# A change to a kernel

A Trainium2 kernel in raw Bass. Each change is traced through the code before it is run; then its result is given, and at the end why.

## The inputs

From the reference program:

~~~python
D_MODEL = 1024
BATCH = 1
SEQ = 512
DEPTH = 1
N_HEADS = 8
N_KV_HEADS = 2
HEAD_DIM = 64
GQA_GROUP = N_HEADS // N_KV_HEADS
ATTN_DIM = N_HEADS * HEAD_DIM
KV_DIM = N_KV_HEADS * HEAD_DIM
WINDOW = 128
ATTN_BLOCK = 128
ROT_DIM = HEAD_DIM // 4
ROPE_THETA = 500000.0
CONV_DIM = D_MODEL // 2
CONV_WIDTH = 3
SPLIT_SIZES = (ATTN_DIM, KV_DIM, KV_DIM, CONV_DIM, CONV_DIM, CONV_DIM, D_MODEL, D_MODEL)
PROJ_WIDTH = sum(SPLIT_SIZES)
SPLIT_POINTS = tuple(int(v) for v in np.cumsum(SPLIT_SIZES)[:-1])
N_GROUPS = 4
EXPERTS_PER_GROUP = 8
N_EXPERTS = N_GROUPS * EXPERTS_PER_GROUP
TOP_K = 2
D_FF_EXPERT = D_MODEL // 4
MOE_BLOCK = 128
NORM_EPS = 1e-6
MASK_VALUE = -1e30
DEPTH_2 = 2
ROPE_DIM = HEAD_DIM // 4
Q_BLOCK = 128
D_FF = 4 * D_MODEL
A_HEADS = 8
A_NOPE = HEAD_DIM - ROPE_DIM
A_KV_RANK = 256
IDX_HEADS = 8
IDX_DIM = 64
TOPK_MAX = 256
B_HEADS = 8
C_HEADS = 16
C_KV_GROUPS = 2
C_HPG = C_HEADS // C_KV_GROUPS
CMP_LEN = 32
CMP_STRIDE = 16
CMP_HIDDEN = 2 * HEAD_DIM
def setup_inputs(seed=0):
    out = dict(first_inputs(seed))
    for name, value in second_inputs(seed + 1).items():
        if name != "x":
            out[name + "_2"] = value
    return out
def setup_inputs(seed=0):
    import zlib
    import numpy as np
    out = dict(_drawn_inputs(seed))
    spreads = {}
    factors = {'q_norm_g': 6.533,
     'k_norm_g': 6.849,
     'attn_sink': 8.0,
     'b_router_group': 7.468,
     'b_router_expert': 4.617,
     'attn_norm_2': 3.842,
     'a_kv_norm_2': 8.0,
     'a_kidx_norm_2': 6.146,
     'c_b_gate_2': 18.426,
     'c_pe_k_2': 134.875,
     'c_pe_v_2': 188.552,
     'final_norm_2': 22.824,
     'mlp_norm_2': 4.717}
    for name, (base, spread) in spreads.items():
        noise = np.random.default_rng([zlib.crc32(name.encode()), seed]).standard_normal(out[name].shape)
        drawn = base * np.exp(spread * noise) if base else spread * noise
        out[name] = __import__('jax').numpy.asarray(drawn.astype(out[name].dtype))
    for name, factor in factors.items():
        out[name] = (out[name] * factor).astype(out[name].dtype)
    return out
~~~

## The kernel

This version passes the check below. Parts that the changes do not touch are left out, as marked.

~~~python
import concourse.bass as bass
from concourse import mybir
from concourse.alu_op_type import AluOpType as ALU
from contextlib import ExitStack
import numpy as np
F32 = mybir.dt.float32
F32R = mybir.dt.float32r
I32 = mybir.dt.int32
ACT = mybir.ActivationFunctionType
X = mybir.AxisListType.X
P = 128
T = 512
NT = T // P
D = 1024
KD = D // P
# ... lines 16 to 24 left out
PAIRS = E // 2
LATE = PAIRS - 2
# ... lines 27 to 38 left out
AHEAD, MORE_BANKS, PRESPLIT = 2, 16, (82, 86, 90, 94)
# ... lines 40 to 52 left out
for _n, _w in (("ident", P), ("before", P), ("upto", T), ("band", 3 * P), ("causal", T), ("cmp", NT * 32),
# ... lines 54 to 57 left out
GAINS = {"norm1_g": 0, "norm2_g": 8, "attn0": 16, "mlp0": 32, "attn1": 24, "mlp1": 40}
NORMS = tuple(GAINS)
CONVW, CONVB = 48, 60
# ... lines 61 to 67 left out
def constants():
# ... lines 69 to 72 left out
    put("ident", p == j)
    put("before", p < j)
    put("upto", np.concatenate([p <= j, np.ones((P, T - P), bool)], 1))
# ... lines 76 to 98 left out
    steps, job = [], 0
# ... lines 100 to 108 left out
MLP_PIECES = [(kind, e, n) for kind, e, _ in MLP_STEPS
              for n in range(PRODUCTS if kind == "down" and e < LAST else UP_JOBS)]
MLP_PIECE_AT = {piece: i for i, piece in enumerate(MLP_PIECES)}
MLP_FIRST = {(kind, e): first for kind, e, first in MLP_STEPS}
# ... lines 113 to 119 stand in the diff
               ("turn_qi", 4), ("forget", 1), ("bq", 4), ("turn_aq", 4), ("bk", 4),
               ("ao", 3 * NT), ("tail3", NT + KD),
               ("mlp0", MLP_JOBS - NT), ("tail4", NT + KD + 1),
               ("nk", 2 * NT - 1), ("nv", 2 * NT), ("nqa", NT), ("cmpa", 5), ("nqb", 2 * NT), ("cmpb", 2), ("nqc", NT), ("cmpc", 2),
               ("nsa", 8), ("no", 3 * NT), ("tail5", NT + KD), ("mlp1", MLP_JOBS)):
    JOBS[_n], WIDTH[_n] = _at, _w
# ... lines 126 to 130 left out
TAIL = {"wo": 1, "ao": 3, "mlp0": 4, "no": 5}
SPLIT_NORMS = (3, 4, 5)
def job(stage, i):
# ... lines 134 to 141 stand in the diff
    return JOBS[stage] + i if n < 0 else JOBS[f"tail{TAIL[stage]}"] + (0, 1, 2, 5)[n]
# ... lines 143 to 149 stand in the diff
    while n in APART:
        n -= 2
    return n
# ... lines 153 to 156 left out
EARLY = (("cc", "cc", 0), ("cx", "cx", 0), ("cb", "cb", 0), ("ga0", "ga", 0), ("ga1", "ga", 4), ("gc0", "gc0", 0),
# ... lines 158 to 160 left out
def split_pieces():
    pieces = []
    def stage(chunk, k, cuts, name, first, per):
        for n, (c0, c1) in enumerate(cuts):
            pieces.append((chunk, k, c0, c1, job(name, first + per * (n + 1) - 1), start))
    halves = ((0, 256), (256, 512))
    start = 0
    stage("q", KD, halves, "q", 0, NT)
    start = len(pieces)
    for chunk, name, first in EARLY:
        stage(chunk, KD, [(m * P, (m + 1) * P) for m in range(4)], name, first, 1)
# ... lines 172 to 178 left out
    for name in ("ai", "aq", "bv"):
        stage(name, KD, halves, name, 0, NT)
    for l, name in enumerate(("ao", "no")):
        start = len(pieces)
        for c in range(2):
            stage(f"{name}{c}", KD, halves, name, 2 * NT * c, NT)
        for kind, e, first in MLP_STEPS:
            if kind == "up":
                stage(f"up{l}{e}", KD, [(f * P, (f + 1) * P) for f in range(UP_JOBS)], f"mlp{l}", first, 1)
# ... lines 188 to 191 left out
        if l == 0:
            stage("nk", KD, halves, "nk", 0, NT)
            stage("nv", KD, ((0, 192), (192, 304)), "nv", 0, NT)
            for c in range(2):
                stage(f"nq{c}", KD, halves, "nq", 2 * NT * c, NT)
    return pieces
SPLIT = split_pieces()
# ... lines 199 to 224 left out
def weight_plan(w):
    plan = []
    def kview(a):
        return a.rearrange("(k p) n -> p k n", p=P)
    def cols(name, a, c0, c1, last=None):
        plan.append((name, [(0, KD * (c1 - c0), c1 - c0, 0, c1 - c0, kview(a)[:, :, c0:c1])], last))
# ... lines 231 to 237 stand in the diff
        cols(name, w_in, c0, c1, last)
    whole("ap", kview(w["w_attn_proj"][0]), "mergea+7")
    whole("cp", kview(w["w_conv_proj"][0]), "mergec+7")
# ... lines 241 to 244 left out
    plan.append(("ax", [(0, KD * 352, 352, o, o + c1 - c0, kview(ab)[:, :, c0:c1])
                        for o, c0, c1 in ((0, 512, 784), (272, 1296, 1368), (344, 2904, 2912))], "ax"))
# ... lines 247 to 253 left out
    def mlp(l):
        down = kview(w["mlp_w2_2"][l])
        for kind, e, _ in MLP_STEPS:
# ... lines 257 to 262 left out
    for name, c0, c1 in (("nk", 1024, 1536), ("nv", 1536, 1840), ("nq0", 0, 512)):
        cols(name, cw, c0, c1)
    for n, kind in enumerate("kv"):
# ... lines 266 to 276 left out
def build(nc, w, out):
    ctx = ExitStack()
    with ctx:
# ... lines 280 to 287 left out
        def sem(name):
            return ctx.enter_context(nc.semaphore(name))
# ... lines 290 to 300 left out
        vec = sb("vec", [P, 64])
# ... lines 302 to 307 left out
        psO = [ctx.enter_context(nc.psum_tensor(f"psO{i}", [P, 512], F32)) for i in range(2)]
# ... lines 309 to 312 left out
        ident = cst("ident")
        upto = cst("upto")
        ones = upto[:, P:2 * P]
# ... lines 316 to 327 left out
        a1_parts = (("qk", 2560), ("v", NT * 2 * WIDE), ("qT", 2048), ("u", 2056), ("conv", 2048),
                    ("ga", 4096), ("gc", 4096))
# ... lines 330 to 334 left out
        ga = a1["ga"].rearrange("p (m n) -> p m n", m=KD)
# ... lines 336 to 345 left out
        a3_at = {name: sum(n for _, n in a3_parts[:k]) for k, (name, _) in enumerate(a3_parts)}
        a4_parts = (("queries", 4096), ("probs", 1024), ("cmp_scores", 2048), ("more_probs", 1024), ("keys", 4096), ("kv", NT * 776),
# ... lines 348 to 359 left out
        a1_gc = sum(n for _, n in a1_parts[:-1])
# ... lines 361 to 367 left out
        ap_hi = [over(f"ap_hi{i}", [P, KD * P], "big", sum(n for _, n in a1_parts[:4]) + KD * P * i) for i in range(2)]
        wo_hi = [over(f"wo_hi{i}", [P, 2048], "big", sum(n for _, n in a1_parts[:k])) for i, k in enumerate((2, 3))]
        a1_qT = sum(n for _, n in a1_parts[:2])
        band_q = over("band_q", [P, 8, T], "big", a1_qT)
        band_k = over("band_k", [P, 2, 2, T], "big", 0)
        turns = [n for n, _, _ in weight_plan(w) if n != "experts" and n[:-1] not in ("up1", "down1")]
# ... lines 374 to 381 left out
        assert BIG - 2048 >= sum(n for _, n in a3_parts)
# ... lines 383 to 444 left out
        early_in_lo = sem("early_in_lo")
# ... lines 446 to 736 left out
        for name, pieces, _ in plan:
# ... lines 738 to 773 left out
        def copied(eng, n, i=0):
            eng.wait_ge(proj_evacuated[n % 2], i * 5 + (n // 2 + 1))
        def copied_all(eng, name, count):
            for n in range(max(0, count - 2), count):
                copied(eng, JOBS[name] + n)
# ... lines 779 to 783 left out
        def raw_piece(c):
            name, k, c0, c1, _, _ = SPLIT[c]
# ... lines 786 to 814 left out
        def part(parts, c):
            _, k, c0, c1, _, _ = SPLIT[c]
# ... lines 817 to 841 left out
        def piece_used(eng, c):
# ... lines 843 to 845 left out
            if SPLIT_AT["nk"] <= c < SPLIT_AT["nk"] + 2:
                consumed(eng, 0, len(MLP_PIECES) - 4 + 2 * (c - SPLIT_AT["nk"]))
# ... lines 848 to 864 left out
        def _(sp):
# ... lines 866 to 878 left out
            def experts():
# ... lines 880 to 896 left out
                product(sp, job("wo", WIDTH["wo"] - 1))
# ... lines 898 to 941 left out
            for name, pieces, last in plan:
# ... lines 943 to 960 left out
                for piece in pieces:
                    first, words, width, c0, c1, src = piece[0:6]
                    p0, p1 = piece[6] if len(piece) > 6 else (0, P)
                    dst = ring[p0:p1, s, first:first + words].rearrange("p (k n) -> p k n", n=width)[:, :, c0:c1]
                    sp.dma_start(dst, src).then_inc(w_arrived[s], 16)
                held[s] = last_use(name, last)
                if name == f"down0{LAST - 1}":
                    held[spare_slot[0]] = (proj_ready, job("mlp0", MLP_FIRST["down", LAST - 1] + DOWN_JOBS - 1) + 1)
# ... lines 969 to 975 left out
        def _(pool):
# ... lines 977 to 985 left out
            nc.gpsimd.memset(zeros, 0.0).then_inc(zeroed, 1)
            pool.wait_ge(one_ready, 1)
            for t in range(NT):
# ... lines 989 to 994 stand in the diff
                nc.gpsimd.tensor_tensor(conv_lo[:, m, :], conv[:, m, :], conv_hi[:, m, :].bitcast(F32), ALU.subtract)\
                    .then_inc(conv_in_lo, 1)
            for c in range(SPLIT_AT["cp"], SPLIT_AT["ai"]):
# ... lines 998 to 1051 left out
            def layer(l, out):
# ... lines 1053 to 1058 left out
                norm_low(TAIL[out], 0)
                for c in pieces[2:]:
                    split_weight(c)
                if l == 0:
                    split_weight(SPLIT_AT["nk"])
                    norm_low(TAIL["mlp0"], 0)
                    split_weight(SPLIT_AT["nk"] + 1)
# ... lines 1066 to 1084 left out
            for name in ("nk", "nv", "nq0", "nq1"):
                for c in range(2):
                    then_split(SPLIT_AT[name] + c)
                    if name == "nk" and c == 0:
                        product(pool, job("nk", 0))
# ... lines 1090 to 1107 left out
        def _(pe):
            def need(name):
                pe.wait_ge(w_arrived[slot_of[name]], arrived_at[name])
            def begin(n, i=0):
                if n in APART:
                    return bank(n)
                before = before_in_bank(n)
                if before >= 0:
                    copied(pe, before)
                return bank(n)
            def turn(n, sources, i=0):
                o = begin(n, i)
                for c, a in enumerate(sources):
                    k = a.shape[0]
                    ins = pe.transpose(o[:, c * P:c * P + k], a, ident[0:k, 0:k])
                ins.then_inc(proj_ready, 1)
            def token_major(stage, name, width, first=0, before_norm=None):
                need(name)
                s = slot(name)
                for t in range(NT):
                    o = begin(job(stage, first + t))
# ... lines 1129 to 1134 left out
            def feature_major(first, name, some=range(4), between=None):
                need(name)
                s = slot(name)
                for m in some:
                    o = begin(first + m)
# ... lines 1140 to 1146 left out
            def norm_tile(n, t):
                if n == TAIL["mlp0"] and t == 0:
                    pe.wait_ge(sum_taken, KEPT_SUMS)
                for half in range(2):
                    pe.wait_ge(normed, rows_normed(n, t, half))
                    if (n == 0 or n in SPLIT_NORMS) and t == NT - 1:
                        copied(pe, norm_turn(n, 0, half))
                    turn(norm_turn(n, t, half), [norm_rows[n][:, t, (4 * half + k) * P:(4 * half + k + 1) * P] for k in range(4)])
# ... lines 1155 to 1170 left out
            def norm(n):
                for t in range(NT):
                    norm_tile(n, t)
# ... lines 1174 to 1242 left out
            def split_token_major(stage, chunk, first, low, before_norm=None, high=chunks(hT_hi), halves=range(2), after_norm=None, skip=0, rows_in=None, behind=None):
                for half in halves:
                    c = MERGE_AT[chunk, half] if stage == "wo" else SPLIT_AT[chunk] + half
                    wh, wl = piece(c)
                    for t in range(0 if half else skip, NT):
# ... lines 1248 to 1251 left out
                        split_product(job(stage, first + NT * half + t), wh.shape[2],
# ... lines 1253 to 1256 left out
                        if after_norm and not half and t == 0:
                            norm_tile(after_norm, NT - 1)
                        if behind:
                            behind(t)
            def first_merged():
                wh, wl = piece(MERGE_AT["wo0", 0])
                out = [begin(job("wo", t))[:, 0:256] for t in range(2)]
# ... lines 1264 to 1279 left out
            def pair_values(k):
                it = pairs[k]
                o, v = psO[it["bank"] % 2], bv if it["fox"] else vh
# ... lines 1283 to 1306 left out
            def pair_attention():
                for i in range(n_pairs + VALUE_LAG + AHEAD):
# ... lines 1309 to 1311 left out
                    if 0 <= k < n_pairs:
# ... lines 1313 to 1315 left out
                        for b in range(pairs[k]["t"] + 1):
                            ins = pe.transpose(psT[k % 2][:, b * P:(b + 1) * P], pair_probs[k % PROBS][:, b * P:(b + 1) * P], ident)
# ... lines 1318 to 1323 left out
            def first_hidden(first, after, c):
                out = [begin(first + f) for f in range(2)]
                for h in range(2):
                    some = slice(2 * h * P, 2 * (h + 1) * P)
                    for part_of_d in range(2):
# ... lines 1329 to 1338 left out
                        if not h and not part_of_d:
                            norm_tile(after, NT - 1)
            def mlp(l):
                stage = f"mlp{l}"
                for kind, e, first in MLP_STEPS:
                    c = SPLIT_AT.get(f"{kind}{l}{e}")
                    if kind == "up":
                        if not e:
                            first_hidden(job(stage, first), (TAIL["ao"], TAIL["no"])[l], c)
                        for f in range(0 if e else 2, UP_JOBS):
                            wh, wl = piece(c + f)
                            split_product(job(stage, first + f), T,
# ... lines 1351 to 1356 left out
                    else:
                        pe.wait_ge(hidden_lo, (l + 1) * UP_JOBS)
                        pe.wait_ge(hidden_hi, (l + 1) * UP_JOBS)
                        for half in range(2):
                            upper, lower = piece(c + 2 * half), piece(c + 2 * half + 1)
                            for t in range(NT):
                                split_product(job(stage, first + NT * half + t), 512,
                                              [(hid_hi[:, k, t * P:(t + 1) * P], hid_lo[:, k, t * P:(t + 1) * P],
                                                *(w[:, k % 2, :] for w in (lower if k >= 2 else upper))) for k in range(UP_JOBS)])
                                if half and stage in TAIL:
                                    tail(TAIL[stage], t)
            def down_part(l, e, q):
# ... lines 1369 to 1382 left out
                            ins = pe.matmul(KEPT_BANK[q][t][:, :], a[:, k, at], b[:, k, :],
                                            start=(not e and k == 0 and a is hi and b is wh),
                                            stop=(e == LAST - 1 and k == 1 and a is lo))
                if q in KEPT:
# ... lines 1387 to 1406 stand in the diff
            for name, stage, first in EARLY[:-2]:
                split_feature_major(JOBS[stage] + first, name, hT_hi_early)
            pe.wait_ge(early_in_moved, KD)
            split_feature_major(JOBS["gc0"], "gc0", hT_hi)
# ... lines 1411 to 1415 left out
            for j in range(4):
                for t in range(NT):
                    ins = pe.transpose(query_bank(j)[:, t * P:(t + 1) * P], qk[:, t, j * P:(j + 1) * P], ident)
                ins.then_inc(query_turned, 1)
            for g in range(2):
                for t in range(NT):
                    for half in range(2):
                        ins = pe.matmul(query_bank(4 + g)[HD * half:HD * (half + 1), t * P:(t + 1) * P],
                                        qk[:, t, 512 + HD * g:512 + HD * (g + 1)], ident, start=True, stop=True)
# ... lines 1425 to 1428 left out
            def conv_gates(step):
                if step == 2:
                    gate_tile(3)
                if step == CONV_STEP:
                    copied_all(pe, "gc1", 4)
# ... lines 1434 to 1436 left out
                for at in range(first, first + 4) if 0 <= first < 12 * (KD - 1) else ():
                    m, k, which = at // 12, at % 12 // 3, at % 3
                    n, c = JOBS["mergec"] + m, MERGE_AT["cp", m // 2]
                    if at % 12 == 0:
                        piece(c)
                        begin(n)
# ... lines 1443 to 1450 left out
            for c in range(4):
# ... lines 1452 to 1457 left out
                for t in range(NT):
                    ins = pe.transpose(attn_bank(c)[:, t * P:(t + 1) * P], tok[:, t, c * P:(c + 1) * P], ident)
# ... lines 1460 to 1462 left out
            merges = [begin(first_whole + m)[:, :] for m in range(2)]
# ... lines 1464 to 1481 left out
            split_token_major("wo", "wo1", 2 * NT, chunks(merged_lo), TAIL["wo"], chunks(merged_hi))
            def plain_products(count):
                for _ in range(count):
                    pe.matmul(psS[1][:, 0:160], ident, upto[:, 0:160], start=True, stop=True)
# ... lines 1486 to 1492 left out
            o = begin(n)
# ... lines 1494 to 1503 left out
            o = begin(n)
# ... lines 1505 to 1508 left out
            def gate_table():
                o = begin(JOBS["gates"])
# ... lines 1511 to 1522 left out
            def down(b):
# ... lines 1524 to 1527 left out
                for part in range(2):
                    o = begin(n + part)
# ... lines 1530 to 1657 left out
            copied_all(pe, "turn_small", 4)
            pe.wait_ge(latent_weights, 48)
            for j in range(4):
                o = begin(JOBS["kh"] + j)
# ... lines 1662 to 1665 left out
            for t in range(NT):
                o = begin(JOBS["vh"] + t)
# ... lines 1668 to 1672 left out
            o = begin(JOBS["forget"])
            for t in range(NT):
                ins = pe.matmul(o[0:8, t * P:T], sp_terms[:, t, :], upto[:, 0:T - t * P], start=(t == 0),
                                stop=(t == NT - 1))
            ins.then_inc(proj_ready, 1)
            copied_all(pe, "turn_qi", 4)
            def index_pair(c0):
                for c in (c0, c0 + 1):
# ... lines 1681 to 1694 left out
            copied_all(pe, "turn_aq", 4)
            copied_all(pe, "bk", 4)
# ... lines 1697 to 1701 left out
            split_token_major("ao", "ao1", 2 * NT, low, TAIL["ao"])
            mlp(0)
            low = chunks(hT_lo)
            split_token_major("nk", "nk", 0, low, after_norm=TAIL["mlp0"])
# ... lines 1706 to 1715 left out
            copied_all(pe, "cmpa", 5)
            pe.wait_ge(cmp_zeroed, 3)
            for c, kind in enumerate("kv"):
                need("w1" + kind)
                w1 = slot("w1" + kind)
                o = begin(JOBS["cmpb"] + c)
# ... lines 1722 to 1727 left out
            def keys(c):
                for t in range(NT):
                    for half in range(2):
                        ins = pe.matmul(key_bank(c)[HD * half:HD * (half + 1), t * P:(t + 1) * P],
                                        kv2[:, t, 256 + HD * c:256 + HD * (c + 1)], ident, start=True, stop=True)
                ins.then_inc(nsa_turned, 1)
            def early_query(j):
                for t in range(NT):
                    ins = pe.transpose(early_bank(j)[:, t * P:(t + 1) * P], tok[:, t, j * P:(j + 1) * P], ident)
# ... lines 1737 to 1752 left out
            o = begin(JOBS["cmpc"])
# ... lines 1754 to 1758 left out
            o = begin(JOBS["cmpc"] + 1)
# ... lines 1760 to 1768 left out
            def compressed_scores(n):
                if n == 0:
                    copied_all(pe, "cmpc", 2)
# ... lines 1772 to 1775 left out
                o = begin(nsa_job("cmp", n))
# ... lines 1777 to 1782 left out
            def nsa_values(k):
                it, bank_of = nsa[k], nsa[k]["bank"]
                o = psO[bank_of % 2]
# ... lines 1786 to 1792 left out
                else:
# ... lines 1794 to 1796 left out
                    for branch in range(2):
                        pt = [turned_probs[(k - 3 + 2 * branch + g) % TURNED] for g in range(2)]
                        for b in range(it["t"] + 1):
                            for g in range(2):
                                ins = pe.matmul(o[HD * g:HD * (g + 1), at:at + P], v2[:, b, branch, g, 0:HD],
# ... lines 1802 to 1809 stand in the diff
                            late_query(n)
                        else:
                            compressed_scores(n)
                    if i < n_nsa:
# ... lines 1814 to 1818 left out
                        if i == MORE_BANKS:
# ... lines 1820 to 1822 left out
                        if it["kind"] == "cmp":
                            for b in range(2):
                                ins = pe.transpose(o[:, b * P:(b + 1) * P],
                                                   cmp_scores[:, 2 * it["c"] + b, it["t"] * P:(it["t"] + 1) * P], ident)
# ... lines 1827 to 1832 left out
                    if 0 <= k < n_nsa:
# ... lines 1834 to 1838 left out
                        for b in range(nsa[k]["n"] // P):
                            ins = pe.transpose(psT[k % 2][:, b * P:(b + 1) * P], probs[k % PROBS][:, b * P:(b + 1) * P], ident)
# ... lines 1841 to 1851 left out
            split_token_major("no", "no1", 2 * NT, low, TAIL["no"], high)
            mlp(1)
        @block.scalar
        def _(act):
# ... lines 1856 to 1862 left out
            def evac(n, o, width=512, f=ACT.Copy, **kw):
                product(act, n)
                A(o, bank(n)[:, 0:width], f, **kw).then_inc(proj_evacuated[n % 2], 1)
            def norm_tile(n, t):
                c = slice(NT * n + t, NT * n + t + 1)
                nth = NT * n + t + 1
                if n == 2:
                    act.wait_ge(combined, t + 1)
                else:
                    copied(act, job("wo", WIDTH["wo"] + t))
                A(norm_rows[n][:, t, :], x[:, t, :], ACT.Square, accum_out=ss[:, c]).then_inc(sumsq_ready, 1)
                act.wait_ge(mean_ready, nth)
                A(rstd[:, c], ss[:, c], ACT.Sqrt).then_inc(root_ready, 1)
                act.wait_ge(rstd_ready, nth)
                normal = norm_rows[n][:, t, :]
                if n == 1:
                    normal = normal.rearrange("p (k m) -> p m k", k=KD)
                A(normal, x[:, t, :] if n != 1 else x[:, t, :].rearrange("p (m k) -> p m k", k=KD), ACT.Copy,
                  scale=rstd[:, c]).then_inc(normed, 1)
# ... lines 1882 to 1886 left out
            def final_tile(t):
                c, nth = slice(NT * len(NORMS) + t, NT * len(NORMS) + t + 1), NT * len(NORMS) + t + 1
                copied(act, job("mlp1", WIDTH["mlp1"] + t - NT))
# ... lines 1890 to 1892 left out
            def split_norm(n):
                at, stage = SPLIT_NORMS.index(n), {3: "ao", 4: "mlp0", 5: "no"}[n]
                cut = 512 if stage == "mlp0" else 768
                if stage == "mlp0":
                    act.wait_ge(sum_taken, KEPT_SUMS)
                for t in range(NT):
                    copied(act, job(stage, MLP_FIRST["down", LAST] + t if stage == "mlp0" else 2 * NT + t))
                    A(norm_rows[n][:, t, 0:cut], x[:, t, 0:cut], ACT.Square, accum_out=part_ss[:, NT * at + t:NT * at + t + 1])\
                        .then_inc(part_squares, 1)
                for t in range(NT):
                    c, nth = slice(NT * n + t, NT * n + t + 1), NT * n + t + 1
                    copied(act, job(stage, WIDTH[stage] + t))
# ... lines 1905 to 1917 left out
                if stage == "mlp0":
                    evac(job("nk", 0), kv2[:, 0, 0:256], 256)
                for half in range(2):
                    norm_high(n, NT - 1, half)
            def norm_high(n, t, half):
                m = norm_turn(n, t, half)
                copied(act, m)
                A(hT_hi[:, 4 * half:4 * half + 4, t * P:(t + 1) * P], turned_whole(t, half), ACT.Copy).then_inc(normed_hi, 1)
            def norm(n):
                for t in range(NT):
                    norm_tile(n, t)
                if n == 1:
                    act.wait_ge(normed, NT * 2)
                    act.dma_start(rows_dram.rearrange("(t p) d -> p t d", p=P), tok[:, :, :]).then_inc(rows_stored, 16)
            def attention(first, count, meanwhile=None):
                for i in range(first, first + count + 2):
# ... lines 1934 to 1936 left out
                    if first <= k < first + count:
# ... lines 1938 to 1942 left out
                    if i < first + count:
# ... lines 1944 to 1960 left out
            def out_projection(name):
# ... lines 1962 to 1965 left out
                A(small[:, 310:311], ident[:, 0:1], ACT.Sqrt)
# ... lines 1967 to 1969 left out
                split_norm(TAIL[name])
# ... lines 1971 to 1988 left out
            def mlp(l):
                for i, (kind, e, n) in enumerate(MLP_PIECES):
# ... lines 1991 to 2016 left out
                    if (kind, e) == ("down", LAST) and n in (1, 3):
# ... lines 2018 to 2023 left out
                        if l == 0:
                            split_weight(SPLIT_AT["nk"] + n // 2)
            def first_squares(t):
                act.wait_ge(x_loaded[t], 16)
                A(tok[:, t, :], x[:, t, :], ACT.Square, accum_out=ss[:, t:t + 1]).then_inc(sumsq_ready, 1)
            def first_root(t):
# ... lines 2030 to 2036 stand in the diff
                    .then_inc(proj_evacuated[n % 2], 1)
            act.wait_ge(one_ready, 1)
            A(small[:, 310:311], one, ACT.Sqrt)
            for dst, src in loads:
                act.dma_start(dst, src).then_inc(const_loaded, 16)
# ... lines 2042 to 2061 stand in the diff
            for c in range(2):
                split_weight(SPLIT_AT["cc"] + c)
            act.wait_ge(early_in_hi, KD)
            act.wait_ge(early_in_lo, KD)
            for k in range(KD):
                A(hT_hi[:, k, :], hT_hi_early[:, k, :].bitcast(F32), ACT.Copy).then_inc(early_in_moved, 1)
            for m in range(4):
                evac(JOBS["cc"] + m, u[:, m, 1:T + 1])
                then_split(SPLIT_AT["cc"] + m)
            act.wait_ge(head_mean, 1)
            A(qss[:, 0:40], qss[:, 0:40], ACT.Sqrt).then_inc(head_root, 1)
            for c in range(8):
                then_split(SPLIT_AT["cx"] + c)
            act.wait_ge(early_in_moved, KD)
            for m in range(KD):
                evac(JOBS["ga"] + m, ga[:, m, :], f=ACT.Sigmoid)
                then_split(SPLIT_AT["ga0"] + m)
            def conv_gate(c, m):
                evac(JOBS[f"gc{c}"] + m, gc[:, 4 * c + m, :], f=ACT.Sigmoid)
                then_split(SPLIT_AT[f"gc{c}"] + m)
            product(act, JOBS["ga"] + KD - 1)
# ... lines 2083 to 2093 left out
            A(small[:, 310:311], ident[:, 0:1], ACT.Exp)
            act.wait_ge(params_loaded, PARAM_LOADS * 16)
            def gates_and_weights(step):
                if step == 2:
                    evac(JOBS["gc1"] + 3, gc[:, KD - 1, :], f=ACT.Exp, scale=-1.0)
# ... lines 2099 to 2117 left out
            norm(1)
# ... lines 2119 to 2152 left out
            def spill_block(j):
# ... lines 2154 to 2158 left out
                A(ey[:, 0, 0:512], psO[0][:, :], ACT.Copy)
                A(ey[:, 0, 512:1024], psO[1][:, :], ACT.Copy).then_inc(spill_copied, 1)
# ... lines 2161 to 2169 left out
            A(small[:, 310:311], ident[:, 0:1], ACT.Sqrt)
            def second_high(t):
                for half in range(2):
                    copied(act, norm_turn(2, t, half))
# ... lines 2174 to 2184 left out
            norm(2)
# ... lines 2186 to 2194 left out
            def index_queries(half, tiles):
                for t in tiles:
                    evac(JOBS["ai"] + NT * half + t, tok[:, t, 512 + 256 * half:768 + 256 * half], 256)
# ... lines 2198 to 2248 left out
            def pair_attention():
                for i in range(n_pairs + VALUE_LAG + AHEAD + 2):
# ... lines 2251 to 2267 left out
                    if 0 <= k < n_pairs and k % 8 == 7:
                        act.wait_ge(p_values, batches_before(k))
                        A(hT_hi[:, pairs[k]["chunk"], :], psO[pairs[k]["bank"] % 2][:, :], ACT.Copy).then_inc(p_out_hi, 1)
# ... lines 2271 to 2273 left out
            for half in range(2):
                for t in range(NT):
                    n = job("nk", NT * half + t)
                    if half == 0:
                        if t:
                            evac(n, kv2[:, t, 0:256], 256)
# ... lines 2280 to 2284 left out
                then_split(SPLIT_AT["nk"] + half)
# ... lines 2286 to 2327 left out
            def nsa_attention():
                for i in range(n_nsa + VALUE_LAG + AHEAD + 2):
# ... lines 2330 to 2333 left out
                    if i - 1 in NSA_STEPS:
# ... lines 2335 to 2337 left out
                        else:
                            evac(nsa_job("cmp", n), cmp_scores[:, n, :])
# ... lines 2340 to 2355 left out
                    if k in bank_ending:
                        it = nsa[k]
                        act.wait_ge(n_values, values_before(k))
                        A(nsa_out_hi[it["c"]][:, :, it["t"] * P:(it["t"] + 1) * P],
                          psO[it["bank"] % 2][:, :].rearrange("p (j n) -> p j n", j=4), ACT.Copy).then_inc(n_out_hi, 1)
# ... lines 2361 to 2365 left out
            evac(JOBS["cmpc"], kc, 64)
# ... lines 2367 to 2370 left out
        def _(dve):
# ... lines 2372 to 2385 left out
            def norm_scale(n, t):
                c, nth = slice(NT * n + t, NT * n + t + 1), NT * n + t + 1
                dve.wait_ge(sumsq_ready, nth)
                ts(ss[:, c], ss[:, c], 1.0 / D, EPS, ALU.mult, ALU.add).then_inc(mean_ready, 1)
                dve.wait_ge(root_ready, nth)
                nc.vector.reciprocal(rstd[:, c], rstd[:, c]).then_inc(rstd_ready, 1)
            def split_norm(n, add):
# ... lines 2393 to 2410 left out
                for t in (2, 3):
                    add(t)
                    norm_whole(n, t - 2, (0,))
                    mean(t)
                    norm_whole(n, t - 2, (1,))
                    inverse(t)
                norm_low(n, 1)
                norm_whole(n, 2)
                norm_whole(n, 3)
                norm_low(n, 2)
                norm_low(n, 3)
            def norm_whole(n, t, halves=range(2)):
# ... lines 2423 to 2430 stand in the diff
                    gains = row_gain if n == 1 else vec[:, g:g + KD]
                    gain = gains[:, 4 * half:4 * half + 4].unsqueeze(2).broadcast_to([P, 4, P])
                    tt(dst, evac_to(m).rearrange("p (k n) -> p k n", k=4), gain, ALU.mult).then_inc(proj_evacuated[m % 2], 1)
# ... lines 2434 to 2438 left out
            def norm(n, add=None):
                for t in range(NT):
                    if add:
                        add(t)
                    if t >= 2:
                        norm_whole(n, t - 2)
                    norm_scale(n, t)
                norm_whole(n, NT - 2)
                norm_whole(n, NT - 1)
# ... lines 2448 to 2471 left out
            def add_to_x(stage, i, t, c0, c1):
                n = job(stage, i)
                xs = x[:, t, c0:c1]
                tt(xs, evac_to(n)[:, 0:c1 - c0], xs, ALU.add).then_inc(proj_evacuated[n % 2], 1)
# ... lines 2476 to 2491 left out
            def attention(first, count, meanwhile=None):
                for i in range(first, first + count + 6):
                    if first + 5 <= i and i - 5 in ending:
                        weigh(ending[i - 5])
                    if i < first + count:
# ... lines 2497 to 2510 left out
            def quad_out(g):
                return psO[g % 2][:, 0:QUAD * WIDE].rearrange("p (j d) -> p j d", d=WIDE)
# ... lines 2513 to 2532 left out
            def out_projection(name):
# ... lines 2534 to 2536 left out
                split_norm(TAIL[name], lambda t: add_to_x(name, 3 * NT + t, t, 768, 1024))
# ... lines 2538 to 2601 left out
            def mlp(l):
                for kind, e, first in MLP_STEPS:
# ... lines 2604 to 2635 left out
                    else:
# ... lines 2637 to 2646 left out
                            add_last(t, 0)
                        for what in kept[15:]:
                            add_kept(l, *what)
                        (final_norm if l else lambda add: split_norm(4, add))(lambda t: add_last(t, 1))
# ... lines 2651 to 2663 stand in the diff
            for k in range(KD):
                dve.wait_ge(early_in_hi, k + 1)
                tt(hT_lo_early[:, k, :], hT[:, k, :], hT_hi_early[:, k, :].bitcast(F32), ALU.subtract).then_inc(early_in_lo, 1)
            for g in range(2):
                for t in range(NT):
                    n = JOBS["q"] + NT * g + t
                    nc.vector.tensor_copy(qk[:, t, 0:512].rearrange("p (j g d) -> p j g d", j=4, g=2)[:, :, g, :],
# ... lines 2671 to 2677 stand in the diff
            qss3 = qss[:, 0:40].rearrange("p (t h) -> p t h", t=NT)
            for t in range(NT):
                last = tt(squares[:, t, :], qk[:, t, :], qk[:, t, :], ALU.mult)
            link(last)
            link(nc.vector.tensor_reduce(qss3, sq4, X, ALU.add))
            ts(qss[:, 0:40], qss[:, 0:40], 1.0 / HD, EPS, ALU.mult, ALU.add).then_inc(head_mean, 1)
            for m in range(4):
                n = JOBS["cx"] + m
                o = evac_to(n)
                copied(dve, JOBS["cc"] + m)
                tt(u[:, m, 1:T + 1], o[:, :], u[:, m, 1:T + 1], ALU.mult).then_inc(proj_evacuated[n % 2], 1)
            copied_all(dve, "cx", 4)
            for m in range(4):
                cw = [vec[:, CONVW + 4 * j + m:CONVW + 4 * j + m + 1] for j in range(3)]
                cb = vec[:, CONVB + m:CONVB + m + 1]
                link(ts(conv[:, m, :], u[:, m, 0:T], cw[0], cb, ALU.mult, ALU.add))
# ... lines 2694 to 2696 left out
                n = JOBS["cb"] + m
# ... lines 2698 to 2716 left out
            def conv_part(step):
                if 3 <= step < 7:
                    if step == 3:
                        product(dve, JOBS["gc1"] + 3)
                    copied(dve, JOBS["cb"] + step - 3)
# ... lines 2722 to 2743 left out
            for m in range(KD):
                n = JOBS["mergea"] + m
                tt(ga[:, m, :], evac_to(n)[:, :], ga[:, m, :], ALU.mult).then_inc(proj_evacuated[n % 2], 1)
                copied(dve, JOBS["mergec"] + m)
                copied(dve, n)
                tt(merged_whole[:, m, :], ga[:, m, :], gc[:, m, :], ALU.add).then_inc(merged, 1)
# ... lines 2750 to 2755 left out
            norm(1, lambda t: add_to_x("wo", 3 * NT + t, t, 768, 1024))
# ... lines 2757 to 2817 left out
            def over(dst, src, bounds, count, op):
                each_step = a2["w3"][:, 256:256 + count * (KD - 1)].rearrange("p (c n) -> p c n", c=count)
                step(tt(each_step, src.unsqueeze(2).broadcast_to([P, count, KD - 1]),
                        bounds.unsqueeze(1).broadcast_to([P, count, KD - 1]), op))
# ... lines 2822 to 2880 left out
            def late_slots():
                tt(late_gate, gate_parts[:, 0:2], gate_parts[:, 2:4], ALU.add)
                shifts = a2["s"][:, 240:240 + 2 * NT].rearrange("p (b t) -> p b t", b=2)
                for t in range(NT):
                    last = ts(shifts[:, :, t], second[:, LATE:PAIRS], -64.0 - P * t, None, ALU.add)
# ... lines 2886 to 3094 left out
            def query_rope(pieces, temps=temps):
# ... lines 3096 to 3098 left out
                g, first, count = pieces[0] // 2, 4 * (pieces[0] % 2), 4 * len(pieces)
# ... lines 3100 to 3145 left out
            def compressed_values():
                n = JOBS["cmpc"] + 1
                o = evac_to(n)
                for q in range(4):
                    last = nc.vector.tensor_copy(vcBD[32 * q:32 * q + 32, HD * q:HD * q + HD],
                                                 o[32 * q:32 * q + 32, HD * (q % 2):HD * (q % 2) + HD])
                last.then_inc(proj_evacuated[n % 2], 1)
# ... lines 3153 to 3233 left out
~~~

## The check

Each version is built for the chip and then run in the instruction-level simulator with its race detector on. The run must end, and the outputs must be finite and agree with the reference within bounds. A version can fail by a data race, a semaphore race, a deadlock, NaN or inf, wrong values, a read of memory that it has not written, or a refusal by the build. The simulator fills memory that was never written with NaN and refuses most reads of bytes that still belong to an earlier tile.

## Change 1, to the kernel above

~~~diff
--- before.py
+++ after.py
@@ -113,7 +113,7 @@
 JOBS, WIDTH = {}, {}
 _at = 0
 for _n, _w in (("vec", 1),
-               ("norm0", KD + 1), ("kv", NT - 1), ("q", 2 * NT), ("cc", 4), ("cx", 4), ("cb", 4), ("ga", KD),
+               ("norm0", KD), ("kv", NT), ("q", 2 * NT), ("cc", 4), ("cx", 4), ("cb", 4), ("ga", KD),
                ("gc0", 4), ("gc1", 4), ("mergec", KD), ("mergea", KD), ("wo", 3 * NT), ("tail1", NT + KD),
                ("ranks", 1), ("table", 1), ("gates", 1), ("moe", 5 * PAIRS), ("late", 2),
                ("norm2", KD), ("ai", 2 * NT), ("aq", 2 * NT), ("bv", 2 * NT), ("turn_small", 4), ("kh", 4), ("vh", NT),
@@ -134,8 +134,6 @@
     if stage == "nq":
         name, first = ("nqa", 0) if i < NT else ("nqb", NT) if i < 3 * NT else ("nqc", 3 * NT)
         return JOBS[name] + i - first
-    if stage == "kv":
-        return JOBS["kv"] + i - 1 if i else JOBS["norm0"] + 3 * 2
     if stage == "nk":
         return JOBS["nk"] + i - 1 if i else JOBS["tail4"] + NT + 3 * 2
     n = i - WIDTH[stage]
@@ -143,7 +141,7 @@
 def norm_turn(n, t, half):
     if n in TAIL.values():
         return JOBS[f"tail{n}"] + (3, 6, 8, 11 if n == 4 else 10)[t] + half
-    return JOBS[f"norm{n}"] + 2 * t + half + (n == 0 and t == NT - 1)
+    return JOBS[f"norm{n}"] + 2 * t + half
 APART = {norm_turn(n, t, half): (t, half) for n in (0,) + SPLIT_NORMS for t in range(NT) for half in range(2)}
 def before_in_bank(n):
     n -= 2
@@ -231,7 +229,7 @@
     def whole(name, src, last=None):
         plan.append((name, [(0, SLOT, SLOT // src.shape[1], 0, SLOT // src.shape[1], src)], last))
     w_in = w["w_in"][0]
-    for name, c0, c1, last in (("kv", 512, 768, ("kv", NT - 1)), ("q", 0, 512, "q+7"), ("cc", 1280, 1792, "cc+3"),
+    for name, c0, c1, last in (("kv", 512, 768, "kv+3"), ("q", 0, 512, "q+7"), ("cc", 1280, 1792, "cc+3"),
                                ("cx", 1792, 2304, "cx+3"), ("cb", 768, 1280, "cb+3"),
                                ("ga0", 2304, 2816, "ga+3"), ("ga1", 2816, 3328, "ga+7"),
                                ("gc0", 3328, 3840, "gc0+3"), ("gc1", 3840, 4352, "gc1+3")):
@@ -989,6 +987,8 @@
                 pool.wait_ge(rstd_ready, t + 1)
                 nc.gpsimd.tensor_scalar(tok[:, t, :], x[:, t, :], rstd[:, t:t + 1], one, ALU.mult, ALU.mult).then_inc(normed, 1)
             for c in range(SPLIT_AT["cp"]):
+                if c == 1:
+                    pool.wait_ge(early_in_lo, KD)
                 split_weight(c)
             for m in range(4):
                 pool.wait_ge(conv_in_hi, m + 1)
@@ -1387,20 +1387,16 @@
                     ins.then_inc(down_product, 1)
             pe.wait_ge(const_loaded, CONST_LOADS * 16)
             turn(JOBS["vec"], [vec_rows[:, :]])
-            copied(pe, JOBS["vec"])
-            for t in range(NT - 1):
-                norm_tile(0, t)
+            norm(0)
             need("kv")
             for t in range(NT):
-                o = begin(job("kv", t))
+                o = begin(JOBS["kv"] + t)
                 for half in range(2):
                     copied(pe, norm_turn(0, t, half))
                 for k in range(KD):
                     ins = pe.matmul(o[:, 0:256], hT[:, k, t * P:(t + 1) * P], slot("kv")[:, k * 256:(k + 1) * 256],
                                     start=(k == 0), stop=(k == KD - 1))
                 ins.then_inc(proj_ready, 1)
-                if t == 0:
-                    norm_tile(0, NT - 1)
             pe.wait_ge(early_in_hi, KD)
             pe.wait_ge(early_in_lo, KD)
             split_token_major("q", "q", 0, chunks(hT_lo_early), high=chunks(hT_hi_early))
@@ -1802,8 +1798,13 @@
                                                 pt[g][:, b * P:(b + 1) * P], start=(it["first"] and not branch and b == 0),
                                                 stop=False)
                 ins.then_inc(n_values, 1)
+            def beside_first_scores(count):
+                for _ in range(count):
+                    pe.matmul(psO[1][:, 0:160], ident, upto[:, 0:160], start=True, stop=True)
             def nsa_attention():
                 for i in range(n_nsa + VALUE_LAG + AHEAD):
+                    if 4 <= i < MORE_BANKS:
+                        beside_first_scores(2)
                     if i in NSA_STEPS:
                         what, n = NSA_JOBS[NSA_STEPS.index(i)]
                         if what == "query":
@@ -2030,7 +2031,7 @@
                 act.wait_ge(mean_ready, t + 1)
                 A(rstd[:, t:t + 1], ss[:, t:t + 1], ACT.Sqrt).then_inc(root_ready, 1)
             def kv_out(t):
-                n = job("kv", t)
+                n = JOBS["kv"] + t
                 product(act, n)
                 A(qk[:, t, 512:640], bank(n)[:, 0:P], ACT.Copy)
                 A(v1[:, t, :, 0:HD], bank(n)[:, P:2 * P].rearrange("p (g d) -> p g d", g=2), ACT.Copy)\
@@ -2042,20 +2043,17 @@
             for t in range(NT):
                 first_squares(t)
                 first_root(t)
-                if t == 1:
-                    evac(JOBS["vec"], vec[:, :], 64)
+            evac(JOBS["vec"], vec[:, :], 64)
             copied(act, JOBS["vec"])
             act.wait_ge(const_loaded, CONST_LOADS * 16)
-            for half in range(2):
-                copied(act, norm_turn(0, NT - 2, half))
-            kv_out(0)
             split_weight(SPLIT_AT["q"])
             for half in range(2):
                 copied(act, norm_turn(0, NT - 1, half))
             for k in range(KD):
-                if k == 6:
-                    kv_out(1)
+                if k == 3:
+                    kv_out(0)
                 A(hT_hi_early[:, k, :], hT[:, k, :], ACT.Copy).then_inc(early_in_hi, 1)
+            kv_out(1)
             split_weight(SPLIT_AT["q"] + 1)
             kv_out(2)
             kv_out(3)
@@ -2423,8 +2421,8 @@
                 g = GAINS[NORMS[n]]
                 for half in halves:
                     m = norm_turn(n, t, half)
-                    if n in (0, TAIL["mlp0"]) and (t, half) == (NT - 1, 1):
-                        copied(dve, job("nk" if n else "kv", 0))
+                    if n == TAIL["mlp0"] and (t, half) == (NT - 1, 1):
+                        copied(dve, job("nk", 0))
                     if n in SPLIT_NORMS and 2 * t + half >= 6:
                         dve.wait_ge(normed_lo_first, 2 * SPLIT_NORMS.index(n) + 2 * t + half - 5)
                     dst = turned_whole(t, half) if n in SPLIT_NORMS else hT[:, 4 * half:4 * half + 4, t * P:(t + 1) * P]
@@ -2651,13 +2649,11 @@
                         plain_added.clear()
             nc.vector.memset(u[:, :, 0:T + 2:T + 1], 0.0)
             nc.vector.memset(v1[:, :, :, HD:HD + 1], 1.0)
-            for t in range(NT - 1):
+            for t in range(NT):
                 norm_scale(0, t)
             dve.wait_ge(const_loaded, CONST_LOADS * 16)
             copied(dve, JOBS["vec"])
-            norm_whole(0, 0)
-            norm_scale(0, NT - 1)
-            for t in range(1, NT):
+            for t in range(NT):
                 norm_whole(0, t)
             for half in range(2):
                 copied(dve, norm_turn(0, NT - 1, half))
@@ -2671,7 +2667,7 @@
                                           evac_to(n)[:, 0:256].rearrange("p (j d) -> p j d", j=4))\
                         .then_inc(proj_evacuated[n % 2], 1)
             copied_all(dve, "q", 2 * NT)
-            copied_all(dve, "kv", WIDTH["kv"])
+            copied_all(dve, "kv", NT)
             qk4 = qk.rearrange("p t (h d) -> p (t h) d", d=HD)
             squares = a1["ga"][:, 0:NT * 640].rearrange("p (t n) -> p t n", t=NT)
             sq4 = squares.rearrange("p t (h d) -> p t h d", d=HD)
~~~

### Trace

Step 1. Hunks in order.
- Job table: `norm0` goes from KD+1=9 to 8 and `kv` from 3 to 4. The sum stays 12, so every later number stands. It touches the parity of `proj_evacuated[n % 2]`.
- `job`: the special case for "kv" goes. `norm_turn`: the extra +1 for the last tile goes, so `APART` changes.
- `weight_plan`: kv's last use becomes "kv+3".
- Pool: a wait on `early_in_lo` before piece 1.
- PE start: `copied(pe, vec)` goes, `norm(0)` runs whole, and kv jobs run in order.
- PE nsa: two added matmuls into `psO[1][:, 0:160]` for each i in 4..15.
- ACT: `kv_out` numbering, `evac(vec)` after the loop, a removed wait on tile 2, `kv_out(0)` at k==3 and `kv_out(1)` after the loop.
- DVE: the wait in `norm_whole` for n=0 goes, all norm_scale calls come first, and `copied_all(dve, "kv", NT)`.

Step 2. Numbers. `vec`=0 and `norm0` starts at 1, so turns are (0,0)=1, (0,1)=2, up to (3,0)=7 and (3,1)=8. `kv`=9..12 and `q`=13, the same q as before. PE issues 0, 1..8, 9..12, so each `proj_ready` increment falls in job order and `product(n)` keeps its meaning.

Step 3. Removed `copied(pe, JOBS["vec"])`: can something overwrite job 0's bank before ACT reads it? Jobs 1..8 are in `APART`, and `begin` returns their bank with no wait. The reuse wait in `norm_tile` is only for t==3 on tile 0's turns, which fits six separate banks for three tiles. The body of `bank` is left out. The first ordinary job of even parity is 10: `before_in_bank(10)` walks 8, 6, 4, 2 to 0, and `copied(pe, 0)` waits. Job 9 walks 7, 5, 3, 1 to -1, and no earlier ordinary job of odd parity exists. `begin(10)` therefore carries the wait.

Step 4. Can increments of `proj_evacuated` arrive out of order? Parity 0: job 0 by ACT, then 2, 4, 6, 8 by DVE, which runs `copied(dve, JOBS["vec"])` first. Then come 10 and 12 by ACT. Parity 1: 1, 3, 5, 7 by DVE, then 9 and 11 by ACT. ACT executes `copied(act, norm_turn(0, NT - 1, half))`, that is [1]>=4 and [0]>=5, before its first `kv_out`. So job 9's increment is always the fifth of its parity, and job 10's the sixth. The old wait in `norm_whole` was needed because kv's job 7 came before turns 8 and 9; it has no such case left. For q, `begin(13)` waits for 11 (count 6) and `begin(14)` for 12 (count 7), so DVE's increments follow ACT's. No wait has two possible meanings here.

Step 5. First tiles for deadlock. ACT does squares and roots for t=0..3, needing `mean_ready` from DVE. DVE's `norm_scale(0, 0..3)` needs only `sumsq_ready` and `root_ready`. Neither touches vec inside those loops. Pool scales tok after each `rstd_ready` and increments `normed`. PE transposes vec after `const_loaded`; the loads are issued by ACT ahead of its loop. ACT then evacuates vec, DVE proceeds with `norm_whole(0, 0)`, and PE's tile 3 waits for turns 1 and 2 at [1]>=1 and [0]>=2. DVE can deliver both from PE's tile 0. The chain moves.

Step 6. kv against the early high copy. PE kv0 waits for turns 1 and 2, kv1 for vec and turns 3 and 4, kv2 for `copied(9)`, kv3 for `copied(10)`. ACT: k=0,1,2, then `kv_out(0)`, k=3..7, `kv_out(1)`. kv0 needs nothing from ACT's k loop, and kv3 needs `kv_out(1)`, which needs only kv1. ACT's piece 0 split ahead of it could depend on PE only by reuse of a piece buffer; its body is left out, but piece 0 is the first and PE has consumed none. PE waits for `early_in_hi` only after kv3 is issued. No cycle.

Step 7. Data of kv. The matmul for tile t reads `hT[:, k, t*P:...]` after both turns of t are copied, and t=3 waits for 7 and 8. `kv_out` writes `qk` columns 512:640 and `v1` 0:HD, as before. DVE squares qk after `copied_all(dve, "kv", NT)`, waiting jobs 11 and 12. The old form waited the same two numbers, and they stand for tiles 2 and 3 now; 9 and 10 are implied by the counts. The weight slot is held to "kv+3" = job 12, the reader of tile 3, in the same form as "q+7".

Step 8. Pool's added wait: can it block its own producer? `early_in_lo` reaches 8 from DVE, which needs `early_in_hi` from ACT's k loop. ACT there needs `kv_out(0)`, hence PE kv0, hence DVE's copies. Pool's contribution, four `normed` increments, precedes the wait in program order, and piece 0 is split before it. ACT's second q split comes after the loop. The only printed producer gives exactly KD increments, so the wait can be met and has one meaning.

Step 9. Added matmuls: legality. `ident` [P, P] and `upto[:, 0:160]` are F32 constants, as in `plain_products`; the output is 160 fp32 columns, 640 bytes of one 2 KiB bank. The result is not wanted.

Step 10. Do they disturb an open sum? With start=True they clear the bank's written bits in all four quadrants, as the Trainium skill's PSUM page states, so an open group in `psO[1]` would be lost. Values use `psO[bank_of % 2]`. A pair of branches takes four turned probs, `(k - 3 + 2 * branch + g)`, and the evacuated output has j=4 slots, so the first bank takes about 16 items beyond its cmp item. Bank 1's values then begin near k=17, and values lag i by VALUE_LAG+AHEAD. That lies beyond i=15. Matmuls write PSUM in program order, so the last extra product precedes bank 1's first value, whose start=True clears it. The item list is not printed, so the count is inferred.

Step 11. Does another engine still read `psO[1]` at i=4? Pair attention's last output was consumed via `p_out_hi` before the ao projection, long before. `key_bank` and `early_bank` are left out; were they to name `psO[1]`, DVE could still be reading. The printed lines do not show that alias, and the start at i=4 leaves unseen waits before it. This remains the open risk.

Step 12. Weighing. The job renumbering closes on `begin(10)` and on ACT's wait for turns 7 and 8. No printed line shows a fault. The riskiest new access is the write to `psO[1]` at i=4..15; the value order in `bank_of % 2` with its lag is what keeps it apart, with unseen bank assignments as the doubt. The forecast is a pass, with a PSUM race as the likeliest failure.

Verdict before the run: it passes the check (chance of passing: 77 in 100).

### Result

The version passed the check. It also gave the right result on a Trainium2 chip.

## Why change 1 passed

A near version deadlocked:

~~~text
DeadlockException: Deadlock detected!
simulate(): machine quiescent with 9 timeline(s) still parked — deadlock:
  Core 0: DVE waits for ACT, ACT waits for DVE.
  The program has branches, so an instruction said to be still to come may never run.
  Core 0: DVE is stuck at I-16866 (EventSemaphore, just before kernel.py:2377): proj_evacuated0 (Sem111) is 0 and must be >= 1. ACT I-13833 (Activation, kernel.py:1864) would add 1, but comes 1 instruction after I-13831, where ACT is stuck; 265 more instructions would add to it.
[cut]
~~~

From that version to this one:

~~~diff
--- before.py
+++ after.py
@@ -1388,5 +1388,4 @@
             pe.wait_ge(const_loaded, CONST_LOADS * 16)
             turn(JOBS["vec"], [vec_rows[:, :]])
-            copied(pe, JOBS["vec"])
             norm(0)
             need("kv")
@@ -2651,11 +2650,9 @@
             nc.vector.memset(u[:, :, 0:T + 2:T + 1], 0.0)
             nc.vector.memset(v1[:, :, :, HD:HD + 1], 1.0)
-            for t in range(NT - 1):
+            for t in range(NT):
                 norm_scale(0, t)
             dve.wait_ge(const_loaded, CONST_LOADS * 16)
             copied(dve, JOBS["vec"])
-            norm_whole(0, 0)
-            norm_scale(0, NT - 1)
-            for t in range(1, NT):
+            for t in range(NT):
                 norm_whole(0, t)
             for half in range(2):
~~~

The change moves `evac(JOBS["vec"], vec[:, :], 64)` from inside ACT's first loop to after all four tiles. ACT must therefore finish `first_root(3)`, which waits `mean_ready` >= 4, before job 0 can be evacuated. The fourth increment of `mean_ready` comes from DVE's `norm_scale(0, 3)`. The line that keeps this right is `for t in range(NT):` over `norm_scale(0, t)`, which now stands ahead of `copied(dve, JOBS["vec"])`.

The near version ran `norm_scale` for tiles 0 to 2 only, then waited for vec, and left `norm_scale(0, NT - 1)` behind `norm_whole(0, 0)`. The message fits: DVE waits for `proj_evacuated0` >= 1, which is `copied` of job 0, while it is 0. The ACT Activation that would add 1 comes just after the place where ACT is stuck. The message does not name that wait but says that ACT waits for DVE, and the printed wait on DVE next before the evacuation is `mean_ready` >= 4 in `first_root(3)`. The rule comes from the code: each engine's waits run in program order, so an increment placed behind a wait cannot feed that wait.

The kernel before the change was protected by `if t == 1:`, which evacuated vec after two tiles. The PE wait `copied(pe, JOBS["vec"])`, also removed, was outside the cycle reported, which is between DVE and ACT alone.

The trace in hindsight. The forecast was right. Step 5 decided it: it put all four `norm_scale` calls before DVE's wait for vec, and found that they need only `sumsq_ready` and `root_ready`. That is the cycle the near version fell into. The recount holds: turns 1 to 8, kv 9 to 12, q from 13; waits [1]>=4 and [0]>=5 for the last turns; counts 5 and 6 for jobs 9 and 10. Step 3 rested partly on the unprinted `bank`, step 6 on the unprinted `split_weight`, step 10 on an inferred item count, and step 11 on the unprinted `key_bank` and `early_bank`. The pass finds no race on `psO[1]` in the simulator, and the chip gave the right result; neither confirms the guess of bank 1's values starting near k=17.

To carry over. When an evacuation is moved behind a loop of cross-engine handshakes, check that the partner engine issues every increment that loop waits for before its own wait on the evacuation, the last tile included.
